# A change to a kernel

A Trainium2 kernel in raw Bass. Each change is traced through the code before it is run; then its result is given, and at the end why.

## The inputs

From the reference program:

~~~python
D_MODEL = 1024
BATCH = 1
SEQ = 256
DEPTH = 1
MOBA_HEADS = 8
MOBA_HEAD_DIM = 64
MOBA_BLOCK = 256
MOBA_TOPK = 3
MOBA_Q_CHUNK = 64
RG_WIDTH = D_MODEL
RG_BLOCKS = 16
RG_BLOCK_DIM = RG_WIDTH // RG_BLOCKS
RG_CONV = 4
RG_C = 8.0
RG_A_MIN = 0.9
RG_A_MAX = 0.999
DIFF_HEADS = 4
DIFF_HEAD_DIM = 64
DIFF_Q_BLOCK = 128
D_FF = 2816
FFN_CONV = 3
N_BRANCHES = 3
RMS_EPS = 1e-6
MOBA_WIDTH = MOBA_HEADS * MOBA_HEAD_DIM
DIFF_QK_WIDTH = DIFF_HEADS * 2 * DIFF_HEAD_DIM
DIFF_V_WIDTH = DIFF_HEADS * 2 * DIFF_HEAD_DIM
IN_WIDTHS = (MOBA_WIDTH, MOBA_WIDTH, MOBA_WIDTH, DIFF_QK_WIDTH, DIFF_QK_WIDTH, DIFF_V_WIDTH, RG_WIDTH, RG_WIDTH, N_BRANCHES * D_MODEL)
IN_COLS = sum(IN_WIDTHS)
_first_inputs = first_inputs
_narrow_inputs = first_inputs
DEPTH_2 = 2
POOL_WINDOWS = (2, 4, 8, 16)
N_POOL_GROUPS = 4
POOL_GROUP_DIM = D_MODEL // 16
POOL_WIDTH = N_POOL_GROUPS * POOL_GROUP_DIM
HEAD_DIM = 64
N_Q_HEADS = D_MODEL // 128
N_KV_HEADS = 2
GROUP = N_Q_HEADS // N_KV_HEADS
def setup_inputs(seed=0):
    out = dict(first_inputs(seed))
    for name, value in second_inputs(seed + 1).items():
        if name != "x":
            out[name + "_2"] = value
    return out
def setup_inputs(seed=0):
    import zlib
    import numpy as np
    out = dict(_drawn_inputs(seed))
    spreads = {}
    factors = {'pool_scale_2': 3.643, 'attn_sinks_2': 8.0}
    for name, (base, spread) in spreads.items():
        noise = np.random.default_rng([zlib.crc32(name.encode()), seed]).standard_normal(out[name].shape)
        drawn = base * np.exp(spread * noise) if base else spread * noise
        out[name] = jnp.asarray(drawn.astype(out[name].dtype))
    for name, factor in factors.items():
        out[name] = (out[name] * factor).astype(out[name].dtype)
    return out
~~~

## The kernel

This version passes the check below. Parts that the changes do not touch are left out, as marked.

~~~python
import math
from contextlib import ExitStack
import numpy as np
import concourse.bass as bass
from concourse import mybir
P = 128
S = 256
DM = 1024
KT = DM // P
HD = 64
FF = 2816
FT = FF // P
UPT = 2 * FT
NQT = S // P
LAYERS2 = 2
MOBA_H, DIFF_H = 8, 4
ALPHA = (2 * LAYERS2) ** 0.25
# ... lines 18 to 36 left out
def unit_table():
# ... lines 38 to 51 left out
    for l in range(LAYERS2):
        start[f"win2{l}"] = len(units)
        units += [(f"w_win2{l}" if kind == "in" else f"w_merge2{l}", t, 0, 8) for kind, t in PLAN2]
        phase(f"wout2{l}", f"w_out2{l}", KT, (8,))
        phase(f"up2{l}", f"w_up2{l}", UPT, (8,))
        phase(f"down2{l}", f"w_down2{l}", KT, DOWN_PARTS)
    return units, start
UNITS, START = unit_table()
FFNS = ("1", "20", "21")
COLS = {}
def _columns():
# ... lines 63 to 67 left out
    for l in range(LAYERS2):
# ... lines 69 to 98 left out
def schedule():
# ... lines 100 to 136 left out
    for l in range(LAYERS2):
        b = START[f"win2{l}"]
# ... lines 139 to 159 left out
def build(nc, args, out):
# ... lines 161 to 163 left out
    with ctx:
        def sb(name, shape, dt=f32, stack=ctx):
            return stack.enter_context(nc.sbuf_tensor(name, shape, dt))
        def sem(name):
            return ctx.enter_context(nc.semaphore(name))
        raw = sb("raw", [P, RING, 8 * P])
        whi = sb("whi", [P, RING, 8 * P], r32)
        wlo = sb("wlo", [P, RING, 8 * P], r32)
        aligned = sb("aligned", [P, 6, S], r32)
        sb("line_x", [P, 112])
        shifted = sb("shifted", [P, 2 * (KT + 16) - 6, S], r32)
# ... lines 175 to 182 left out
        def first_pair(part):
            at = 14 + 14 * part
            return shifted[:, at:at + 2, :]
        xhi, xlo = tiles_of(KT, (0,)), tiles_of(KT, (0,))
        yhi, ylo = tiles_of(16, (2, 8)), tiles_of(16, (2, 8))
        x = sb("x", [P, KT, S])
        rgw = sb("rgw", [P, 2 * KT, P])
        poolw = sb("poolw", [P, 2 * LAYERS2, P])
# ... lines 191 to 196 stand in the diff
        vec = sb("vec", [P, NCOLS])
        prob = sb("prob", [P, 4, 3 * P])
        probT = sb("probT", [P, 2, 3 * P])
        table = sb("table", [P, 2, 3 * P])
        rope_cs = sb("rope_cs", [P, 2, S])
        tmp = sb("tmp", [P, 4, S])
        acc = sb("acc", [P, 2, S])
        stats = sb("stats", [P, 10])
        small = sb("small", [P, 104])
        sb("line_u", [P, 8])
        with ExitStack() as one:
            u1 = sb("u1", [P, 72, S], stack=one)
        with ExitStack() as two:
            u2 = sb("u2", [P, 44, S], stack=two)
        fhi = sb("fhi", [P, FT, S], r32)
        flo = sb("flo", [P, FT, S], r32)
        dev = sb("dev", [P, KT, S])
        ugate = sb("ugate", [P, 3, S])
        uval = sb("uval", [P, 3, S])
        fprod = sb("fprod", [P, 3, S])
        var_rows, mean_rows = fprod[:, 0, :], fprod[:, 2, :]
        shift_rows = acc[:, 0, :]
        pads = sb("pads", [P, 4, 2, 16 + S])
        zpad = sb("zpad", [P, 2, 2 + S])
# ... lines 221 to 226 left out
        HBG, SPN = 64, 96
        DECAY, ROOT = GATE1 + KT, GATE1 + 2 * KT
        def col(name, i=0, n=1):
            a = COLS[name] + i
            return vec[:, a:a + n]
        def cst(name, n):
            return const[:, CONST[name]:CONST[name] + n]
        ident, swap = cst("ident", P), cst("swap", P)
# ... lines 235 to 241 stand in the diff
        load_x = [sem(f"load_x{i}") for i in range(KT // 2)]
# ... lines 243 to 249 stand in the diff
        tabled = sem("tabled")
        vt_turned, vt_read = sem("vt_turned"), sem("vt_read")
        misc_done, misc_read = sem("misc_done"), sem("misc_read")
        squared, dve_squared, summed, logged, inverted = (
            sem(n) for n in ("squared", "dve_squared", "summed", "logged", "inverted"))
        normed_dve, normed_act, x_hi, x_lo, x_lo_pool = (sem(n) for n in ("normed_dve", "normed_act", "x_hi", "x_lo", "x_lo_pool"))
        res_new = sem("res_new")
        shift_ready, shift_copied, x_shifted, dev_squared, scaled = (
            sem(n) for n in ("shift_ready", "shift_copied", "x_shifted", "dev_squared", "scaled"))
        added_q, added_d = sem("added_q"), sem("added_d")
        dev_summed, mean_ready, var_ready, recentred, recentred_dve, mean_squared, x_kept = (
            sem(n) for n in ("dev_summed", "mean_ready", "var_ready", "recentred", "recentred_dve", "mean_squared", "x_kept"))
        rg_tanh, rg_in, rg_root, rg_hidden, rg_hi, rg_lo, rg_gelu = (
            sem(n) for n in ("rg_tanh", "rg_in", "rg_root", "rg_hidden", "rg_hi", "rg_lo", "rg_gelu"))
        rg_mixed, rg_driven, rg_state, soft_ready = sem("rg_mixed"), sem("rg_driven"), sem("rg_state"), sem("soft_ready")
        conv_start, tap1, conv_done = sem("conv_start"), sem("tap1"), sem("conv_done")
        gelued, product, f_hi, f_lo = sem("gelued"), sem("product"), sem("f_hi"), sem("f_lo")
        branch_read, merged, m_hi, m_lo = sem("branch_read"), sem("merged"), sem("m_hi"), sem("m_lo")
        diff_sq, diff_sum, diff_root, diff_inverse, diff_diag, diff_spread, diff_y, diff_hi, diff_lo = (
            sem(n) for n in ("diff_sq", "diff_sum", "diff_root", "diff_inverse", "diff_diag", "diff_spread", "diff_y", "diff_hi", "diff_lo"))
        copied = sem("copied")
        angles, sines, roped, lam_exp, prep = sem("angles"), sem("sines"), sem("roped"), sem("lam_exp"), sem("prep")
        pooled, pool_y, pool_hi, pool_lo = sem("pooled"), sem("pool_y"), sem("pool_hi"), sem("pool_lo")
        gconv, gconv_hi, gconv_lo = sem("gconv"), sem("gconv_hi"), sem("gconv_lo")
        stored = sem("stored")
        block = ctx.enter_context(nc.Block())
        def wait(eng, s, base, it=0, per=0):
# ... lines 277 to 281 left out
        def repeat(eng, name, count, per, body, peel_first=False):
            rounds = count // per
            lo, hi = (1 if peel_first else 0), rounds - 1
            n0 = START[name]
# ... lines 286 to 301 left out
        def score_bank(j):
            return (ps_score, ps_stat)[j % 2]
        def diff_bank(h):
            return (ps_misc, ps_out, ps_score, ps_stat)[h]
# ... lines 306 to 341 left out
        for l in range(LAYERS2):
            for kind, _ in PLAN2:
                results(f"win2{l}", 1, copied if kind == "in" else branch_read)
            results(f"wout2{l}", KT, res_new)
            results(f"up2{l}", UPT, conv_done)
# ... lines 347 to 354 left out
        def branch_bank(r, which, t):
            return unit_bank[r % 3][:, which * S:(which + 1) * S] if which < 2 else (ps_stat, ps_misc)[t % 2][:, S:2 * S]
        def branch_part(base, t, branch):
            if branch == 0:
                return merged_tile(base, t)
            return tmp[:, 2 * (t % 2) + branch - 1, :]
# ... lines 361 to 364 left out
        def gate_tile(l, branch, t):
            return u1[:, GATE1 + branch * KT + t, :] if l is None else u2[:, GATE2 + branch * KT + t, :]
# ... lines 367 to 373 left out
        LNI = {"ln10": 0, "ln20": 1, "ln11": 2, "ln21": 3}
# ... lines 375 to 380 left out
        for n in NORMS:
            for t in range(KT):
                if n not in LNI:
# ... lines 384 to 386 left out
                if n != NORMS[-1]:
                    LOW[n, t] = tell(x_lo_pool if n not in LNI and t in POOL_LOW else x_lo)
        def square_slot(which, t):
            return t % 2 if which[:3] == "ln2" and 1 <= t <= 4 else t % 4
        @block.sync
        def _(sp):
# ... lines 393 to 417 left out
            for l in range(LAYERS2):
                for n in range(START[f"win2{l}"], START[f"wout2{l}"]):
                    load(n)
                loads(f"wout2{l}", KT, 3)
                loads(f"up2{l}", UPT, 6)
                loads(f"down2{l}", DOWN, 6)
            for t in range(KT):
                sp.wait_ge(*NORMED["ln21", t])
                sp.dma_start(out[:, t, :], x[:, t, :]).then_inc(stored, 16)
            sp.wait_ge(stored, 16 * KT)
        @block.gpsimd
        def _(pool):
            count = [0]
            def link(ins):
                count[0] += 1
# ... lines 433 to 438 stand in the diff
                    if j == 0:
                        pool.wait_ge(load_const, 16)
                    wait(pool, logits, j - 1)
                    pool.tensor_scalar(table[:, j % 2, :], cst("alibi", 3 * P), 2.0 ** -slope, None, ALU.mult).then_inc(tabled, 1)
            def shift_x(which, t, it=0):
                pool.tensor_tensor(tile(x, t, it, 1), tile(x, t, it, 1), as_tile(shift_rows), ALU.add).then_inc(x_shifted, 1)
            def step_shift_x(l, t):
                which = f"ln1{l}"
                if t == 0:
                    pool.wait_ge(shift_copied, LNI[which] + 1)
# ... lines 449 to 452 left out
                    else:
                        pool.wait_ge(x_kept, KT * LNI["ln20"] + KT)
                pool.wait_ge(copied, copies_before(l) + 19 + t)
                shift_x(which, t)
            def step_pool_sums(l):
                link(pool.memset(pads[:, :, :, 0:16], 0.0))
                pool.wait_ge(copied, copies_before(l) + 8)
                for i in range(3):
                    w = 2 ** i
                    link(pool.tensor_tensor(pads[:, i + 1, :, 2 * w - 1:16 + S], pads[:, i, :, 2 * w - 1:16 + S],
                                            pads[:, i, :, w - 1:16 + S - w], ALU.add))
                s16 = u2[64:128, 41, :]
                link(pool.tensor_tensor(s16, pads[64:128, 3, 1, 16:16 + S], pads[64:128, 3, 1, 8:8 + S], ALU.add))
# ... lines 466 to 471 left out
                pool.tensor_tensor(u2[:, 39:41, :], u2[:, 39:41, :], pads[:, 0, :, 16:16 + S], ALU.subtract).then_inc(pooled, 1)
            def step_rg_input(t):
# ... lines 474 to 477 left out
                pool.tensor_scalar(decay, decay, -1.0, 1.0, ALU.mult, ALU.add).then_inc(rg_driven, 1)
# ... lines 479 to 494 left out
            def ffn(f, name, which=None):
                def low(t, it=0):
                    wait(pool, f_hi, FT * f + t + 1, it, 3)
                    pool.tensor_tensor(tile(flo, t, it, 3), tile(fprod, t % 3), tile(fhi, t, it, 3).bitcast(f32), ALU.subtract) \
                        .then_inc(f_lo, 1)
                def body(n, i, it):
# ... lines 501 to 509 left out
                    if which is not None and i % 6 == 5:
                        if i == 5 and isinstance(it, int):
                            pool.wait_ge(shift_copied, LNI[which] + 1)
                            pool.wait_ge(x_kept, KT * LNI[which])
                        shift_x(which, i // 6, it)
                repeat(pool, name, UPT, 6, body, peel_first=True)
                if which is not None:
                    shift_x(which, KT - 1)
                low(FT - 1)
            def merge(base, units):
                for t in range(KT):
                    m = merged_tile(base, t)
                    for branch in (2, 1):
                        done = units * t + (1 if units == 2 and branch == 2 else units)
                        pool.wait_ge(branch_read, BRANCH_BASE[base] + done)
                        ins = pool.tensor_tensor(m, m, branch_part(base, t, branch), ALU.add)
# ... lines 526 to 529 left out
            def add_tile(t, sums, one, other, done, base):
                if t == 1:
                    pool.tensor_tensor(acc[:, sums, :], other, one, ALU.add).then_inc(done, 1)
                elif t > 1:
                    pool.wait_ge(done, base + t - 1)
                    pool.tensor_tensor(acc[:, sums, :], acc[:, sums, :], one, ALU.add).then_inc(done, 1)
            def low_parts(which, src):
                for t in POOL_LOW:
                    pool.wait_ge(*NORMED[which, t])
                    pool.wait_ge(x_hi, XHI[which] + t + 1)
                    pool.tensor_tensor(xlo[t], src[:, t, :], xhi[t].bitcast(f32), ALU.subtract).then_inc(x_lo_pool, 1)
            def add_squares(which):
                for t in range(FIRST_SUMMED if which == "mix" else KT - 1):
# ... lines 543 to 546 left out
                    add_tile(t, 0, dev[:, t, :], dev[:, 0, :], added_q, ACCQ[which])
            def layer_norm(which):
                i = LNI[which]
                for t in range(KT - 1):
                    pool.wait_ge(res_new, RES[which] + t + 1)
                    add_tile(t, 1, dev[:, t, :], dev[:, 0, :], added_d, (KT - 2) * i)
                    pool.wait_ge(dev_squared, KT * i + t + 1)
                    add_tile(t, 0, tmp[:, square_slot(which, t), :], tmp[:, 0, :], added_q, ACCQ[which])
                pool.wait_ge(mean_ready, i + 1)
# ... lines 556 to 562 stand in the diff
                    pool.tensor_scalar(x[:, t, :], dev[:, t, :], col(which[:3] + "_b" + which[3], t), None, ALU.add).then_inc(x_kept, 1)
            add_squares("mix")
            low_parts("mix", dev)
            for n in range(WIN1):
                steps(n)
            merge(0, 2)
            add_squares("ffn")
            low_parts("ffn", dev)
            ffn(0, "up1")
            add_squares("final")
            low_parts("final", x)
            for l in range(LAYERS2):
                for n in range(START[f"win2{l}"], START[f"wout2{l}"]):
                    steps(n)
                merge(KT * (1 + l), 1)
                layer_norm(f"ln1{l}")
                keep(f"ln1{l}")
                ffn(1 + l, f"up2{l}", f"ln2{l}")
                layer_norm(f"ln2{l}")
                if l < LAYERS2 - 1:
                    keep(f"ln2{l}")
        @block.scalar
        def _(act):
            def hi_part(n, it=0, per=0):
                if n >= len(UNITS):
                    return
                blocks = UNITS[n][3]
                wait(act, arrived[n % RING], 16 * (n // RING + 1), it, 16 * per // RING)
                wait(act, unit_done, n - RING + 1, it, per)
# ... lines 592 to 597 stand in the diff
                    act.wait_ge(summed, SUM[which])
                    src, scale = square_sums, 1.0 / DM
                act.activation(var_rows, src, ACT.Ln, scale=scale, bias=eps_col(eps)).then_inc(logged, 1)
                act.wait_ge(logged, SUM[which])
                act.activation(inverse_rows, var_rows, ACT.Exp, scale=-0.5).then_inc(inverted, 1)
            def load_log():
                act.add_instruction(mybir.InstLoadActFuncSet(name=nc.get_next_instruction_name(), act_func_set_id=LN_AND_EXP))
            def eps_col(eps):
                return small[:, 92:93] if eps == RMS_EPS else small[:, 93:94]
            def shift_copy(which):
                act.wait_ge(shift_ready, LNI[which] + 1)
                act.activation(shift_rows, shift_sum, ACT.Copy, scale=-1.0 / P).then_inc(shift_copied, 1)
            def norm_shift(which, last):
                for t in range(KT):
                    act.wait_ge(scaled, KT * LNI[which] + t + 1)
                    act.activation(x[:, t, :] if last else xhi[t], dev[:, t, :], ACT.Identity, bias=col(which[:3] + "_b" + which[3], t)) \
                        .then_inc(normed_act if last else x_hi, 1)
                    if t == 3 and which in NEXT:
                        shift_copy(NEXT[which])
            def norm_hi(which, src, after={}):
                for t in range(KT):
                    if t in after:
                        hi_part(after[t])
                    act.wait_ge(*NORMED[which, t])
                    act.activation(xhi[t], src[:, t, :], ACT.Copy).then_inc(x_hi, 1)
                    if t == 3 and which in NEXT:
                        shift_copy(NEXT[which])
            act.wait_ge(ones_set, 1)
            act.activation(ones_hi[:], ones[:], ACT.Copy).then_inc(ones_copied, 1)
            act.wait_ge(prep, 1)
            load_log()
            for t in range(0, KT, 2):
                act.wait_ge(load_x[t // 2], 16)
                act.activation(dev[:, t, :], x[:, t, :], ACT.Square).then_inc(squared, 1)
            norm_inverse("mix", RMS_EPS)
            hi_part(0)
            norm_hi("mix", dev, {3: 1})
            hi_part(2)
# ... lines 636 to 639 left out
            def step_prepare_sines():
                act.wait_ge(angles, 1)
                act.activation(rope_cs[:, 1, :], tmp[:, 0, :], ACT.Sin).then_inc(sines, 1)
                act.activation(rope_cs[:, 0, :], tmp[:, 0, :], ACT.Sin, scale=0.5).then_inc(sines, 1)
            def step_turn_v(which, half):
                u = MISC[("turn_v", which, half)]
                act.wait_ge(misc_done, u + 1)
                act.activation((va, vc)[which][:, half, :], ps_misc[:], ACT.Copy).then_inc(misc_read, 1)
            def step_turn_v2(l):
                u = MISC[("turn_v2", l)]
                act.wait_ge(misc_done, u + 1)
                act.activation(u2[:, VT2, :], ps_misc[:, 0:S], ACT.Copy).then_inc(misc_read, 1)
# ... lines 652 to 663 left out
            def step_weights(w):
                act.wait_ge(turned, w + 1)
                wait(act, valued, w - 1)
                act.activation(probT[:, w % 2, :], ps_turn[:, 0:3 * P], ACT.Copy).then_inc(turn_read, 1)
            def step_values(w):
                act.wait_ge(valued, w + (1 if 8 <= w < 12 else 2))
                if w < 8:
                    act.activation(yhi[w // 2], ps_out[:, 0:S], ACT.Copy).then_inc(out_hi, 1)
                elif w < 12:
                    h = w - 8
                    act.activation(u1[:, KC + h, :], ps_out[:, 0:S], ACT.Square).then_inc(diff_sq, 1)
                    act.activation(u1[:, QC + h, :], ps_out[:, 0:S], ACT.Copy).then_inc(out_read, 1)
                else:
                    act.activation(yhi[2 + ((w - 12) % 8) // 2], ps_out[:, 0:S], ACT.Copy).then_inc(out_hi, 1)
            def step_diff_sums():
                act.wait_ge(diff_sum, 1)
                act.activation(stats[:, 0:2 * DIFF_H], ps_turn[:, 0:2 * DIFF_H], ACT.Sqrt, scale=1.0 / P, bias=eps_col(RMS_EPS)) \
                    .then_inc(diff_root, 1)
            def step_diff_norm(h):
                act.wait_ge(diff_y, h + 1)
                act.activation(yhi[12 + h], u1[:, QC + h, :], ACT.Copy).then_inc(diff_hi, 1)
            def step_rg_gates(t):
# ... lines 686 to 688 left out
                act.activation(tmp[:, t % 2, :], ps_misc[:, 0:S], ACT.Tanh, scale=0.5, bias=small[:, HBA + t:HBA + t + 1]).then_inc(rg_tanh, 1)
                act.activation(tmp[:, 2 + t % 2, :], ps_misc[:, S:2 * S], ACT.Tanh, scale=0.5, bias=small[:, HBX + t:HBX + t + 1]).then_inc(misc_read, 1)
# ... lines 691 to 693 left out
                act.activation(u1[:, ROOT + t, :], tmp[:, t % 2, :], ACT.Tanh, scale=small[:, SP2 + t:SP2 + t + 1],
                               bias=small[:, SP2 + t:SP2 + t + 1]).then_inc(rg_tanh, 1)
                act.activation(u1[:, DECAY + t, :], tmp[:, t % 2, :], ACT.Exp, scale=small[:, SPN + t:SPN + t + 1],
# ... lines 697 to 703 left out
            def step_rg_split(t):
                act.wait_ge(rg_hidden, t + 1)
                act.activation(yhi[4 + t], u1[:, XR + t, :], ACT.Copy).then_inc(rg_hi, 1)
            def step_pool_mix(l):
                act.wait_ge(misc_done, MISC[("pool_mix", l)] + 1)
                for t in range(2):
                    act.activation(u2[:, 39 + t, :], ps_misc[:, t * S:(t + 1) * S], ACT.Copy, scale=col(f"pool_scale{l}", t)).then_inc(
# ... lines 711 to 713 left out
                act.activation(first_pair(0), u2[:, 39:41, :], ACT.Copy).then_inc(pool_hi, 1)
            def step_gated_conv(l, t):
                act.wait_ge(gconv, 2 * l + t + 1)
                act.activation(yhi[6 + t], u2[:, XC + t, :], ACT.Copy).then_inc(gconv_hi, 1)
# ... lines 718 to 721 left out
            def steps(n, last):
# ... lines 723 to 726 left out
                if n < last:
                    hi_part(n + 3)
# ... lines 729 to 731 left out
            for n in range(WIN1):
# ... lines 733 to 739 left out
                elif place < GATE1:
                    act.activation(u1[:, place, :], ps, ACT.Copy).then_inc(copied, 1)
# ... lines 742 to 749 left out
            def merged_hi(base, t):
                act.wait_ge(merged, base + t + 1)
                act.activation(split_of(base)[0][t], merged_tile(base, t), ACT.Copy, scale=0.5).then_inc(m_hi, 1)
            def merge(first, per_tile, base):
                for t in range(KT + 1):
                    if t < KT:
                        for u in range(per_tile):
                            hi_part(first + per_tile * t + u + 2)
# ... lines 758 to 761 left out
            merge(START["merge1"], 2, 0)
            def square(which, t, it=0):
                if which not in LNI:
                    wait(act, res_new, RES[which] + t + 1, it, 2)
                    act.activation(tile(dev, t, it, 2), tile(x, t, it, 2), ACT.Square).then_inc(squared, 1)
# ... lines 767 to 771 left out
                else:
                    slot = square_slot(which, t)
                    if t >= 4 and (which[:3] == "ln1" or t == 5):
                        act.wait_ge(added_q, ACCQ[which] + t - (3 if which[:3] == "ln1" else 2))
                act.activation(as_tile(tmp[:, slot, :]), tile(dev, t, it, 2), ACT.Square).then_inc(dev_squared, 1)
            def wout(first, which, begun=0):
                for t in range(KT):
                    if t >= begun:
                        hi_part(first + t + 2)
# ... lines 781 to 785 left out
            def down(name, which):
                def body(n, i, it):
                    if i or not isinstance(it, int):
                        hi_part(n + 2, it, 6)
                    if which in LNI and i % 3 == 0 and not (isinstance(it, int) and i == 0):
                        square(which, i // 3 - 1, it)
                    if which not in LNI and i % 3 == 1 and not (isinstance(it, int) and i < 6):
# ... lines 793 to 799 left out
                if which not in LNI:
                    square(which, KT - 2)
                square(which, KT - 1)
            def ffn(f, name, cols, silu):
                def high(t, it=0):
                    wait(act, product, FT * f + t + 1, it, 3)
                    act.activation(tile(fhi, t, it, 3), tile(fprod, t % 3), ACT.Copy).then_inc(f_hi, 1)
                def body(n, i, it):
# ... lines 808 to 811 left out
                    if silu:
                        act.activation(dst, ps, ACT.Copy, scale=tap(cols, 3, 2, i, it)).then_inc(conv_start, 1)
# ... lines 814 to 816 left out
                    hi_part(n + 3, it, 6)
# ... lines 818 to 824 left out
            wout(START["wout1"], "ffn")
            norm_inverse("ffn", RMS_EPS)
            hi_part(START["up1"] + 2)
            norm_hi("ffn", dev)
# ... lines 829 to 831 left out
            hi_part(START["win20"] + 2)
            norm_hi("final", x)
            for l in range(LAYERS2):
                first = START[f"win2{l}"]
                waiting = None
                for p, (kind, t) in enumerate(PLAN2):
                    n = first + p
                    if kind == "in":
                        act.wait_ge(unit_done, n + 1)
                        ps = bank_of(RESULT[f"win2{l}"] + p)[:, 0:S]
                        dst = pads[:, 0, t - 6, 16:16 + S] if t in (6, 7) else u2[:, t, :]
                        if t < 14:
                            act.activation(dst, ps, ACT.Copy).then_inc(copied, 1)
                        else:
                            act.activation(dst, ps, ACT.Tanh, scale=0.5).then_inc(copied, 1)
                    steps(n, first + MIX2)
                    if waiting is not None:
                        merged_hi(KT * (1 + l), waiting)
                    waiting = t if kind == "merge" else None
                merged_hi(KT * (1 + l), KT - 1)
                wout(START[f"wout2{l}"], f"ln1{l}", 1)
                hi_part(START[f"up2{l}"] + 2)
                norm_inverse(f"ln1{l}", LN_EPS)
                norm_shift(f"ln1{l}", False)
                ffn(1 + l, f"up2{l}", f"ffn_2{l}", True)
                down(f"down2{l}", f"ln2{l}")
                if l < LAYERS2 - 1:
                    hi_part(START[f"win2{l + 1}"] + 2)
                norm_inverse(f"ln2{l}", LN_EPS)
                norm_shift(f"ln2{l}", l == LAYERS2 - 1)
        @block.tensor
        def _(pe):
            def product_of(ps, slot, block, hi, lo, first, last):
                w = slice(block * P, (block + 1) * P)
                pe.matmul(ps, whi[:, slot, w], hi, start=first, stop=False)
                pe.matmul(ps, whi[:, slot, w], lo, start=False, stop=False)
                return pe.matmul(ps, wlo[:, slot, w], hi, start=False, stop=last)
            def begin(n, result, it=0, per=0, rper=0, banks=3):
                wait(pe, split_lo, n + 1, it, per)
                if result is not None and result >= banks:
                    ahead = 0 if isinstance(it, int) else rper
                    done, count = FREE[result - banks + ahead]
                    wait(pe, done, count - ahead, it, rper)
            def warm(count, result):
                for _ in range(count):
                    pe.matmul(bank_of(result)[:, S:S + P], ones[:], ones[:], start=True, stop=True)
# ... lines 878 to 881 left out
            def ramp(n, result, ready, order=TOGETHER, split=(xhi, xlo), shift=False):
                hi, lo = split
                met = [0, 0]
                for u, k in order:
# ... lines 886 to 893 left out
                    if shift and (u, k) == (1, 0):
                        pe.matmul(shift_sum, ones_hi[:], hi[0], start=True, stop=True).then_inc(shift_ready, 1)
            def plain(n, result, ps, it=0, per=0, rper=0, ready=None, split=(xhi, xlo)):
                hi, lo = split
                begin(n, result, it, per, rper)
                for k in range(KT):
                    if ready is not None:
# ... lines 901 to 905 left out
            def token_sums(dst, sources):
                for i, (src, ready, count) in enumerate(sources):
                    pe.wait_ge(ready, count)
                    mm = pe.matmul(dst, ones[:], src, start=(i == 0), stop=(i == len(sources) - 1))
                return mm
            def rms(which, result):
                released(result)
                warm(2, result)
                sources = [(acc[:, 0, :], added_q, ACCQ[which] + KT - 2), (dev[:, KT - 1, :], squared, SQ[which] + KT)]
                token_sums(square_sums, sources).then_inc(summed, 1)
                warm(9, result)
            def first_rms(which):
                warm(18, 0)
                mm = token_sums(square_sums, [(dev[:, KT - 2, :], squared, KT // 2), (dev[:, KT - 1, :], dve_squared, KT // 2),
                                              (acc[:, 0, :], added_q, FIRST_SUMMED - 1)])
                mm.then_inc(summed, 1)
                warm(10, 0)
# ... lines 923 to 936 stand in the diff
                u = MISC[("turn_v", which, half)]
                pe.wait_ge(copied, COPIED1[(VA, VC)[which] + 3])
                wait(pe, misc_read, u)
                for t in range(4):
                    mm = pe.transpose(ps_misc[:, t * P:(t + 1) * P], u1[:, (VA, VC)[which] + t, half * P:(half + 1) * P], ident)
                mm.then_inc(misc_done, 1)
            def step_turn_v2(l):
                u = MISC[("turn_v2", l)]
                pe.wait_ge(copied, copies_before(l) + 2)
                wait(pe, misc_read, u)
                for half in range(NQT):
                    mm = pe.transpose(ps_misc[:, half * P:(half + 1) * P], u2[:, V2, half * P:(half + 1) * P], ident)
                mm.then_inc(misc_done, 1)
            def step_rope(l, i):
# ... lines 951 to 954 left out
                pe.matmul(ps_misc[:, 0:S], swap, u2[:, tile, :], start=True, stop=True).then_inc(misc_done, 1)
# ... lines 956 to 970 left out
            def step_weights(w):
# ... lines 972 to 974 left out
                for i in range(3):
                    mm = pe.transpose(ps_turn[:, i * P:(i + 1) * P], prob[:, s, i * P:(i + 1) * P], ident)
# ... lines 977 to 998 left out
            def step_diff_sums():
                pe.wait_ge(diff_sq, DIFF_H)
                for h in range(DIFF_H):
                    for half in range(NQT):
                        mm = pe.matmul(ps_turn[:, 2 * h + half:2 * h + half + 1], u1[:, KC + h, half * P:half * P + P], ones[:, 0:1],
                                       start=True, stop=True, skip_group_check=True)
                mm.then_inc(diff_sum, 1)
            def step_diff_spread(h):
                pe.wait_ge(diff_diag, h + 1)
                pe.matmul(diff_bank(h)[:, 0:S], ones[:], u1[:, VC + h, :], start=True, stop=True).then_inc(diff_spread, 1)
            def step_rg_gates(t):
# ... lines 1010 to 1014 left out
                for g in range(2):
                    mm = pe.matmul(ps_misc[:, g * S:(g + 1) * S], rgw[:, g * KT + t, :], u1[:, XR + t, :], start=True, stop=True,
                                   skip_group_check=True)
                mm.then_inc(misc_done, 1)
            def step_pool_mix(l):
# ... lines 1020 to 1022 left out
                for t in range(2):
                    mm = pe.matmul(ps_misc[:, t * S:(t + 1) * S], poolw[:, 2 * l + t, :], u2[:, 39 + t, :], start=True, stop=True,
# ... lines 1025 to 1051 left out
            def wout(name, base, which):
                split = split_of(base)
                ramp(START[name], RESULT[name], [(m_lo, base + k + 1) for k in range(KT)], split=split)
                for t in range(2, KT):
                    r = RESULT[name] + t
                    plain(START[name] + t, r, bank_of(r)[:, 0:S], split=split)
# ... lines 1058 to 1066 left out
            def down(name, f, which):
                def body(n, i, it):
# ... lines 1069 to 1073 left out
                    if i in (2, 4) and isinstance(it, int) and it == 0:
                        product_of(ps_turn[:, 0:S], n % RING, 0, xhi[0], xlo[0], True, True)
# ... lines 1076 to 1080 left out
            pe.wait_ge(ones_set, 1)
            pe.wait_ge(ones_copied, 1)
# ... lines 1083 to 1090 left out
            merge(START["merge1"], RESULT["merge1"], [[(0, 4), (12, 4)], [(4, 8)]],
# ... lines 1092 to 1097 left out
            for l in range(LAYERS2):
                name = f"win2{l}"
                ramp(START[name], RESULT[name], lows("ln20" if l else "final"), shift=True)
                for p, (kind, t) in enumerate(PLAN2):
                    n, r = START[name] + p, RESULT[name] + p
# ... lines 1103 to 1108 left out
                wout(f"wout2{l}", KT * (1 + l), f"ln1{l}")
                layer_norm(f"ln1{l}", RESULT[f"up2{l}"])
                up(f"up2{l}", f"ln1{l}")
                down(f"down2{l}", 1 + l, f"ln2{l}")
                layer_norm(f"ln2{l}", RESULT[f"down2{l}"] + KT)
        @block.vector
        def _(dve):
# ... lines 1116 to 1120 left out
            def lo_part(n, it=0, per=0):
# ... lines 1122 to 1125 left out
                dve.tensor_tensor(wlo[:, n % RING, w], raw[:, n % RING, w], whi[:, n % RING, w].bitcast(f32), ALU.subtract) \
                    .then_inc(split_lo, 1)
            def low(dst, src, hi, done):
                dve.tensor_tensor(dst, src, hi.bitcast(f32), ALU.subtract).then_inc(done, 1)
# ... lines 1130 to 1135 left out
            def rms(which, gain, dst, between={}):
                dve.wait_ge(inverted, SUM[which])
                for s in range(KT + 2):
                    if s in between:
                        lo_part(between[s])
                    if s < KT:
                        dve.scalar_tensor_tensor(dst[:, s, :], x[:, s, :], col(gain, s), inverse_rows, ALU.mult, ALU.mult) \
                            .then_inc(normed_dve, 1)
                    if s >= 2:
                        low_part(which, s - 2, dst)
# ... lines 1146 to 1159 stand in the diff
                    if s < KT:
                        if s < RECENTRED_BY_DVE:
                            dve.wait_ge(recentred_dve, RECENTRED_BY_DVE * i + s + 1)
                        else:
                            dve.wait_ge(recentred, (KT - RECENTRED_BY_DVE) * i + s + 1 - RECENTRED_BY_DVE)
                        dve.scalar_tensor_tensor(dev[:, s, :], dev[:, s, :], col(g, s), inverse_rows, ALU.mult, ALU.mult).then_inc(scaled, 1)
                    t = s - 2
                    if t >= 0 and not last:
                        dve.wait_ge(x_hi, XHI[which] + t + 1)
                        dve.scalar_tensor_tensor(xlo[t], dev[:, t, :], col(b, t), xhi[t].bitcast(f32), ALU.add, ALU.subtract) \
# ... lines 1170 to 1172 left out
            for t in range(1, KT, 2):
                dve.wait_ge(load_x[t // 2], 16)
                dve.tensor_tensor(dev[:, t, :], x[:, t, :], x[:, t, :], ALU.mult).then_inc(dve_squared, 1)
            dve.wait_ge(load_vec, 16)
            dve.wait_ge(load_ident, 16)
            rms("mix", "norm_mix_g", dev, {2: 0, 6: 1})
            lo_part(2)
            neg, z, z2, poly = (soft[:, i, :] for i in range(4))
            def step_prepare_scalars():
# ... lines 1182 to 1184 left out
                for i in range(2):
                    link(dve.tensor_tensor_reduce(out=lamdot[:], in0=col(f"lq{i + 1}", 0, HD), in1=col(f"lk{i + 1}", 0, HD), scale=1.0,
                                                  scalar=0.0, op0=ALU.mult, op1=ALU.add, accum_out=small[:, LAMS + i:LAMS + i + 1]))
                link(dve.tensor_scalar(neg, col("rg_lambda", 0, KT), -1.0, None, ALU.mult))
                dve.tensor_tensor(small[:, SP2:SP2 + KT], neg, col("rg_lambda", 0, KT), ALU.max).then_inc(prep, 1)
            def step_prepare_turns():
                dve.wait_ge(load_pos, 16)
                dve.wait_ge(load_const, 16)
                link(dve.tensor_copy(tmp[:, 1, :], ipos[:]))
                link(dve.tensor_scalar(tmp[:, 0, :], tmp[:, 1, :], cst("freq", 1), None, ALU.mult))
                link(dve.tensor_scalar(tmp[:, 1, :], tmp[:, 0, :], 1.0 / (2 * math.pi), None, ALU.mult))
                link(dve.tensor_scalar(tmp[:, 1, :], tmp[:, 1, :], ROUND, None, ALU.add))
                link(dve.tensor_scalar(tmp[:, 1, :], tmp[:, 1, :], -ROUND, None, ALU.add))
            def step_prepare_angles():
                for part in TWO_PI:
                    link(dve.scalar_tensor_tensor(tmp[:, 0, :], tmp[:, 1, :], -part, tmp[:, 0, :], ALU.mult, ALU.add))
                dve.tensor_scalar(tmp[:, 0, :], tmp[:, 0, :], PI32, -PI32, ALU.min, ALU.max).then_inc(angles, 1)
            def step_prepare_series():
                dve.wait_ge(lam_exp, 2)
                y = small[:, SP2:SP2 + KT]
                link(dve.tensor_scalar(z, y, 2.0, None, ALU.add))
# ... lines 1206 to 1208 left out
                link(dve.tensor_scalar(poly, z2, 1.0 / 15, 1.0 / 13, ALU.mult, ALU.add))
                terms(11)
            def terms(*ds):
                for d in ds:
                    link(dve.tensor_tensor(poly, poly, z2, ALU.mult))
                    link(dve.tensor_scalar(poly, poly, 1.0 / d, None, ALU.add))
            def step_prepare_sum():
                terms(9, 7, 5, 3)
            def step_prepare_softplus():
# ... lines 1218 to 1220 left out
                link(dve.scalar_tensor_tensor(small[:, SP2:SP2 + KT], poly, 4.0, neg, ALU.mult, ALU.add))
                link(dve.tensor_scalar(small[:, SPN:SPN + KT], small[:, SP2:SP2 + KT], -2.0, None, ALU.mult))
                link(dve.tensor_tensor(small[:, NLAM:NLAM + 1], small[:, LAMS + 3:LAMS + 4], small[:, LAMS + 2:LAMS + 3], ALU.subtract))
                dve.tensor_scalar(small[:, NLAM:NLAM + 1], small[:, NLAM:NLAM + 1], -LAM_INIT, None, ALU.add).then_inc(soft_ready, 1)
                dve.wait_ge(soft_ready, 1)
            def step_prepare_cosines():
                dve.wait_ge(sines, 2)
                link(dve.tensor_tensor(rope_cs[:, 0, :], rope_cs[:, 0, :], rope_cs[:, 0, :], ALU.mult))
                link(dve.tensor_scalar(rope_cs[:, 0, :], rope_cs[:, 0, :], -2.0, 1.0, ALU.mult, ALU.add))
                dve.memset(small[:, 91:92], 0.0).then_inc(prep, 1)
            def step_scores(pair):
                for j in (2 * pair, 2 * pair + 1):
# ... lines 1233 to 1235 left out
                    if slope is not None:
# ... lines 1237 to 1243 left out
                    for q, (a, b) in enumerate(((0, P), (P, 3 * P))):
                        r = dve.tensor_tensor_reduce(out=prob[:, s, a:b], in0=score_bank(j)[:, a:b], in1=tab[:, a:b], scale=HD ** -0.5,
                                                     scalar=-3.0e38, op0=ALU.add, op1=ALU.max, accum_out=neg_max[:, q:q + 1])
                    link(r)
                    if slope is not None:
# ... lines 1249 to 1251 left out
            def step_weights(w):
                js = score_heads(w)
                dve.wait_ge(expd, js[-1] + 1)
                for j in js:
                    s = j % 4
                    total = small[:, ROWSUM + 2 * s:ROWSUM + 2 * s + 2]
                    if w >= 12:
                        link(dve.tensor_tensor(total, total, small[:, SINK + 2 * s:SINK + 2 * s + 2], ALU.add))
# ... lines 1260 to 1266 left out
                for q, a, b in ranges:
                    r = dve.tensor_scalar(prob[:, s, a:b], prob[:, s, a:b], small[:, RECIP + 2 * s + q:RECIP + 2 * s + q + 1], None, ALU.mult)
                    if len(js) == 2:
                        link(r)
                        r = dve.scalar_tensor_tensor(prob[:, s, a:b], prob[:, s1, a:b], r1[:, q:q + 1], prob[:, s, a:b], ALU.mult, ALU.add)
# ... lines 1272 to 1289 left out
            def step_rg_gates(t):
                dve.wait_ge(misc_read, MISC[("rg_gates", t)] + 1)
                xr, decay = u1[:, XR + t, :], u1[:, DECAY + t, :]
                dve.scalar_tensor_tensor(xr, tmp[:, 2 + t % 2, :], 1.0, xr, ALU.add, ALU.mult).then_inc(rg_mixed, 1)
                dve.wait_ge(rg_mixed, t + 1)
                dve.wait_ge(rg_tanh, 3 * t + 3)
                link(dve.scalar_tensor_tensor(xr, decay, 1.0, xr, ALU.add, ALU.mult))
                dve.scalar_tensor_tensor(decay, decay, 1.0, u1[:, ROOT + t, :], ALU.add, ALU.mult).then_inc(rg_in, 1)
            def step_rg_scan(t):
                dve.wait_ge(rg_driven, t + 1)
                dve.tensor_tensor_scan(u1[:, ROOT + t, :], u1[:, DECAY + t, :], u1[:, XR + t, :], 0.0, ALU.mult, ALU.add).then_inc(rg_state, 1)
# ... lines 1301 to 1303 left out
            def step_rope(l, i):
# ... lines 1305 to 1307 left out
                dve.tensor_tensor(tmp[:, 3, :], ps_misc[:, 0:S], rope_cs[:, 1, :], ALU.mult).then_inc(misc_read, 1)
                link(dve.tensor_tensor(t, t, rope_cs[:, 0, :], ALU.mult))
                dve.wait_ge(misc_read, MISC[("rope", l, i)] + 1)
                dve.tensor_tensor(t, t, tmp[:, 3, :], ALU.add).then_inc(roped, 1)
            def step_pool_mix(l):
                dve.wait_ge(pool_hi, l + 1)
                dve.tensor_tensor(first_pair(1), u2[:, 39:41, :], first_pair(0).bitcast(f32), ALU.subtract).then_inc(pool_lo, 1)
            def step_gated_conv(l, t):
# ... lines 1316 to 1321 left out
                for k in (1, 0):
                    link(dve.scalar_tensor_tensor(y, z[:, k:k + S], col(f"conv{l}", 3 * t + k), y, ALU.mult, ALU.add))
# ... lines 1324 to 1332 left out
            def steps(n, last):
# ... lines 1334 to 1339 left out
                if n < last:
# ... lines 1341 to 1344 left out
            def merged_lo(base, t):
                dve.wait_ge(m_hi, base + t + 1)
                hi, lo = split_of(base)
                dve.scalar_tensor_tensor(lo[t], merged_tile(base, t), 0.5, hi[t].bitcast(f32), ALU.mult,
                                         ALU.subtract).then_inc(m_lo, 1)
            def gated(l, n, r, t, branches, base):
# ... lines 1351 to 1354 left out
                for which, branch in enumerate(branches):
                    ins = dve.scalar_tensor_tensor(branch_part(base, t, branch), gate_tile(l, branch, t), 1.0,
                                                   branch_bank(r, which, t), ALU.add, ALU.mult)
# ... lines 1358 to 1368 left out
            def residual(name, t, n, alpha, bank, which, it=0, per=0, tiles=0):
                dst = dev if which in LNI else x
                wait(dve, unit_done, n + 1, it, per)
                dve.scalar_tensor_tensor(tile(dst, t, it, tiles), tile(x, t, it, tiles), alpha, as_tile(bank[:, 0:S]), ALU.mult, ALU.add) \
                    .then_inc(res_new, 1)
            def wout(name, which, alpha, begun=0):
                if which in LNI:
                    dve.wait_ge(x_shifted, KT * (LNI[which] + 1))
                for t in range(KT):
                    if t >= begun:
                        lo_part(START[name] + t + 2)
                    residual(name, t, START[name] + t, alpha, bank_of(RESULT[name] + t), which)
            def up(f, name, cols, width):
                def body(n, i, it):
# ... lines 1383 to 1387 left out
                    dve.scalar_tensor_tensor(dst[:, 1:], ps[:, 0:S - 1], tap(cols, width, 1, i, it), dst[:, 1:], ALU.mult, ALU.add) \
                        .then_inc(tap1, 1)
                    wait(dve, tap1, q - KT + 1, it, 6)
                    dve.scalar_tensor_tensor(dst[:, 2:], ps[:, 0:S - 2], tap(cols, width, 0, i, it), dst[:, 2:], ALU.mult, ALU.add) \
                        .then_inc(conv_done, 1)
                repeat(dve, name, UPT, 6, body, peel_first=True)
            def down(name, which, alpha):
                if which in LNI:
                    dve.wait_ge(x_shifted, KT * (LNI[which] + 1))
# ... lines 1397 to 1409 left out
            for n in range(WIN1):
                if 24 <= PLAN1[n] < 32:
# ... lines 1412 to 1414 left out
                    for back in (1, 2):
                        link(dve.scalar_tensor_tensor(xr[:, back:], ps[:, 0:S - back], col("rg_conv", 5 * t + 3 - back), xr[:, back:],
                                                      ALU.mult, ALU.add))
# ... lines 1418 to 1426 left out
            for l in range(LAYERS2):
                lo_part(START[f"win2{l}"] + 2)
                waiting, base = None, KT * (1 + l)
                for p, (kind, t) in enumerate(PLAN2):
# ... lines 1431 to 1434 left out
                    if waiting is not None:
# ... lines 1436 to 1527 left out
~~~

## The check

Each version is built for the chip and then run in the instruction-level simulator with its race detector on. The run must end, and the outputs must be finite and agree with the reference within bounds. A version can fail by a data race, a semaphore race, a deadlock, NaN or inf, wrong values, a read of memory that it has not written, or a refusal by the build. The simulator fills memory that was never written with NaN and refuses most reads of bytes that still belong to an earlier tile. The race detector takes semaphore waits and drains, with what follows from them, as order. Queue order serves between TensorE's matmuls and transposes, except in the row-tile case below; on another engine it does not order a compute instruction's write after an earlier compute instruction's read, whatever the distance. It also counts as data races, when nothing orders them, two engines on one PSUM bank and 32-partition quadrant, reads included; two matmuls from different row tiles of one tiling mode into one bank and quadrant; and two Pool instructions in which different Q7 cores both read or both write the same 16 partitions, the cores being counted from each operand's start partition. A wait on an engine's compute instruction covers its earlier compute instructions. Most reads of SBUF or PSUM bytes last written under another tensor's name are refused, padding included.

## Change 1, to the kernel above

~~~diff
--- before.py
+++ after.py
@@ -191,6 +191,7 @@
         const = sb("const", [P, NCONST])
         ones = sb("ones", [P, P])
         ones_hi = sb("ones_hi", [P, P], r32)
+        share = sb("share", [P, P])
         ipos = sb("ipos", [P, S], i32)
         soft = sb("soft", [P, 5, KT])
         lamdot = sb("lamdot", [P, HD])
@@ -235,7 +236,7 @@
         bank = [ctx.enter_context(nc.psum_tensor(f"bank{i}", [P, 512], f32)) for i in range(8)]
         unit_bank = bank[0:3]
         ps_score, ps_turn, ps_out, ps_stat, ps_misc = bank[3:8]
-        square_sums, dev_sums, shift_sum = ps_misc[:, 0:S], ps_score[:, 0:S], ps_turn[:, 0:S]
+        square_sums, dev_mean, shift_sum = ps_misc[:, 0:S], ps_score[:, 0:S], ps_turn[:, 0:S]
         inverse_rows = ps_out[:, 0:S]
         load_vec, load_const, load_rg, load_pos, load_ident = (
             sem(n) for n in ("load_vec", "load_const", "load_rg", "load_pos", "load_ident"))
@@ -243,7 +244,7 @@
         arrived = [sem(f"arrived{i}") for i in range(RING)]
         split_hi, split_lo = sem("split_hi"), sem("split_lo")
         unit_done = sem("unit_done")
-        ones_set, ones_copied = sem("ones_set"), sem("ones_copied")
+        ones_set, ones_copied, share_set = sem("ones_set"), sem("ones_copied"), sem("share_set")
         dve_chain, act_chain, pool_chain = sem("dve_chain"), sem("act_chain"), sem("pool_chain")
         scored, logits, expd, weighted, turned, turn_read, valued, out_hi, out_read = (
             sem(n) for n in ("scored", "logits", "expd", "weighted", "turned", "turn_read", "valued", "out_hi", "out_read"))
@@ -433,6 +434,7 @@
                 ins.then_inc(pool_chain, 1)
                 pool.wait_ge(pool_chain, count[0])
             pool.memset(ones[:], 1.0).then_inc(ones_set, 1)
+            pool.memset(share[:], 1.0 / DM).then_inc(share_set, 1)
             def step_table(pair):
                 for j in (2 * pair, 2 * pair + 1):
                     slope = head(j)[5]
@@ -556,7 +558,7 @@
                 for t in range(RECENTRED_BY_DVE, KT):
                     if t == KT - 1:
                         pool.wait_ge(dev_squared, KT * (i + 1))
-                    pool.tensor_tensor(dev[:, t, :], dev[:, t, :], mean_rows, ALU.add).then_inc(recentred, 1)
+                    pool.tensor_tensor(dev[:, t, :], dev[:, t, :], mean_rows, ALU.subtract).then_inc(recentred, 1)
             def keep(which):
                 for t in range(KT):
                     pool.wait_ge(scaled, KT * LNI[which] + t + 1)
@@ -592,6 +594,8 @@
                 act.activation(whi[:, n % RING, 0:blocks * P], raw[:, n % RING, 0:blocks * P], ACT.Copy).then_inc(split_hi, 1)
             def norm_inverse(which, eps):
                 if which in LNI:
+                    act.wait_ge(dev_summed, LNI[which] + 1)
+                    act.activation(var_rows, dev_mean, ACT.Square).then_inc(mean_squared, 1)
                     act.wait_ge(var_ready, LNI[which] + 1)
                     src, scale = var_rows, 1.0
                 else:
@@ -923,14 +927,15 @@
             def layer_norm(which, result):
                 i = LNI[which]
                 released(result)
+                pe.wait_ge(share_set, 1)
                 pe.wait_ge(added_d, (KT - 2) * (i + 1))
-                pe.matmul(dev_sums, ones[:], acc[:, 1, :], start=True, stop=False)
+                pe.matmul(dev_mean, share[:], acc[:, 1, :], start=True, stop=False)
                 pe.wait_ge(added_q, ACCQ[which] + KT - 2)
-                pe.matmul(square_sums, ones[:], acc[:, 0, :], start=True, stop=False)
+                pe.matmul(square_sums, share[:], acc[:, 0, :], start=True, stop=False)
                 pe.wait_ge(res_new, RES[which] + KT)
-                pe.matmul(dev_sums, ones[:], dev[:, KT - 1, :], start=False, stop=True).then_inc(dev_summed, 1)
+                pe.matmul(dev_mean, share[:], dev[:, KT - 1, :], start=False, stop=True).then_inc(dev_summed, 1)
                 pe.wait_ge(dev_squared, KT * (i + 1))
-                pe.matmul(square_sums, ones[:], tmp[:, 3, :], start=False, stop=True).then_inc(summed, 1)
+                pe.matmul(square_sums, share[:], tmp[:, 3, :], start=False, stop=True).then_inc(summed, 1)
                 if which != NORMS[-1]:
                     warm(16, result)
             def step_turn_v(which, half):
@@ -1146,14 +1151,12 @@
             def layer_norm(which, last):
                 i = LNI[which]
                 dve.wait_ge(dev_summed, i + 1)
-                dve.tensor_scalar(mean_rows, dev_sums, -1.0 / DM, None, ALU.mult).then_inc(mean_ready, 1)
-                dve.wait_ge(mean_ready, i + 1)
-                dve.tensor_tensor(var_rows, mean_rows, mean_rows, ALU.mult).then_inc(mean_squared, 1)
+                dve.tensor_copy(mean_rows, dev_mean).then_inc(mean_ready, 1)
                 dve.wait_ge(mean_squared, i + 1)
                 dve.wait_ge(summed, SUM[which])
-                dve.scalar_tensor_tensor(var_rows, square_sums, 1.0 / DM, var_rows, ALU.mult, ALU.subtract).then_inc(var_ready, 1)
+                dve.tensor_tensor(var_rows, square_sums, var_rows, ALU.subtract).then_inc(var_ready, 1)
                 for t in range(RECENTRED_BY_DVE):
-                    dve.tensor_tensor(dev[:, t, :], dev[:, t, :], mean_rows, ALU.add).then_inc(recentred_dve, 1)
+                    dve.tensor_tensor(dev[:, t, :], dev[:, t, :], dev_mean, ALU.subtract).then_inc(recentred_dve, 1)
                 dve.wait_ge(inverted, SUM[which])
                 g, b = which[:3] + "_g" + which[3], which[:3] + "_b" + which[3]
                 for s in range(KT + 2):
~~~

### Trace

1. The diff, hunk by hunk.
- Adds SBUF tensor `share`, [128, 128] fp32.
- Renames `dev_sums` to `dev_mean`, still `ps_score[:, 0:S]`, that is `bank[3]`, columns 0 to 255.
- Adds semaphore `share_set`.
- GpSimd: `pool.memset(share[:], 1.0 / DM)` increments `share_set`.
- GpSimd `layer_norm`: `dev + mean_rows` becomes `dev - mean_rows`.
- ScalarE `norm_inverse`: waits on `dev_summed`, reads `dev_mean`, writes its square to `var_rows` (`fprod[:, 0, :]`), increments `mean_squared`.
- TensorE `layer_norm`: waits on `share_set`; four matmuls use `share` in place of `ones`, into bank 3 (`dev_mean`) and bank 7 (`square_sums`).
- VectorE `layer_norm`: `mean_rows` becomes a copy of `dev_mean`; the wait on `mean_ready` and the squaring go; the variance is a plain subtract; the recentring reads `dev_mean` from PSUM.

2. Is `share` written before it is read? GpSimd writes all of it in one memset, and TensorE runs `pe.wait_ge(share_set, 1)` before its first matmul on `share`. `share_set` has a single increment, so one event alone can meet the wait. The neighbouring `pool.memset(ones[:], 1.0)` writes a different tensor. Growth is 128 × 4 = 512 bytes per partition; the space total cannot be formed, since the lines with `RING`, `NCONST` and `NCOLS` are left out. The write is ordered before the read.

3. Do the values still agree? With `share` equal to 1/1024, a power of two, the matmul sums over 128 partitions give the mean directly in `dev_mean` and the mean of squares in `square_sums`. Before, `mean_rows` held minus the mean and was added; now it holds plus the mean and both engines subtract. `var_rows` becomes mean of squares minus squared mean, as before. The `rms` path still uses `ones[:]` through `token_sums` with `scale = 1.0 / DM`. The arithmetic is unchanged apart from where the square is taken.

4. Are the new operands legal? ScalarE may read PSUM, and `ACT.Square` is already used on `ps_out`. `dve.tensor_tensor(var_rows, square_sums, var_rows, ...)` has one PSUM input, and `dve.tensor_tensor(dev[:, t, :], dev[:, t, :], dev_mean, ...)` has one as well, within the limit of one PSUM tensor input for VectorE. GpSimd reads `mean_rows` in SBUF, not PSUM. `share` has the shape and dtype of `ones`. Each operand fits its engine.

5. Semaphore counts. `LNI` gives i = 0 for `ln10`, 1 for `ln20`, 2 for `ln11`, 3 for `ln21`. TensorE increments `dev_summed` once per `layer_norm`, reaching 1, 2, 3, 4. ScalarE calls `norm_inverse` once for each of these four norms, in the same order, so `mean_squared` reaches 1, 2, 3, 4, and VectorE waits for i + 1. The chain for one norm is `dev_summed`, ScalarE square, `mean_squared`, VectorE subtract, `var_ready`, ScalarE `Ln`. TensorE's increments of `dev_summed` and `summed` wait on `added_d`, `added_q`, `res_new` and `dev_squared`; ScalarE issues the `square` calls of `wout` or `down` before `norm_inverse`, so `dev_squared` does not depend on the new wait. The waits form no cycle.

6. The removed `dve.wait_ge(mean_ready, i + 1)`. It guarded VectorE's own reads of `mean_rows`; both are gone, since the squaring moved and the recentring reads `dev_mean`. GpSimd keeps `pool.wait_ge(mean_ready, i + 1)` before its subtract. The read-after-write on `mean_rows` stays covered for the one reader left.

7. Who touches bank 3 after `dev_summed`, at i = 0 (`ln10`)? TensorE finishes
`pe.matmul(dev_mean, share[:], dev[:, KT - 1, :], start=False, stop=True).then_inc(dev_summed, 1)`, and the value becomes 1.
VectorE runs `dve.wait_ge(dev_summed, i + 1)` and then `dve.tensor_copy(mean_rows, dev_mean).then_inc(mean_ready, 1)`.
ScalarE runs `act.wait_ge(dev_summed, LNI[which] + 1)` and then `act.activation(var_rows, dev_mean, ACT.Square).then_inc(mean_squared, 1)`.
Both instructions read bank 3, columns 0 to 255, partitions 0 to 127, so all four quadrants. Does anything order one before the other? ScalarE waits on nothing else between the two quoted lines; the printed code has it wait on `mean_ready` nowhere, and `mean_ready` for this norm cannot have been reached before VectorE's copy ends. VectorE's wait on `mean_squared` stands after the copy, not before it. What ScalarE waited on earlier (`res_new`, `added_q`, the waits in `hi_part`) comes from instructions issued ahead of this copy, or from other engines that have not seen it: for `ln1` norms `hi_part(START[f"up2{l}"] + 2)` precedes `norm_inverse` and waits on `arrived` and `unit_done`. The Trainium skill, "PSUM — Partial Sum Buffer", states that two different engines on one bank and quadrant at once collide, a ScalarE read against a VectorE read included, and that the readers can receive wrong data. The check counts such a pair as a data race. Both reads hang on the same increment with no order between them, and the same holds for i = 1, 2 and 3 with `dev_summed` at 2, 3 and 4. This is an unordered pair on one PSUM bank.

8. VectorE's later reads of `dev_mean` in the recentring loop. They follow `dve.wait_ge(mean_squared, i + 1)`, which covers ScalarE's read of bank 3, so these do not meet ScalarE's square. Against TensorE's next write of bank 3 (as `score_bank` or the next `dev_mean`): VectorE waits on `recentred_dve` for each of these tiles before `scaled`, and `scaled` leads through `norm_shift` to `x_hi`. The TensorE waits that follow from there are in lines left out.

9. ScalarE's new write of `var_rows`, `fprod[:, 0, :]`. For the `ln2` norms `fprod` was last read by GpSimd's `low` and ScalarE's `high`. The write follows `dev_summed`, which follows TensorE's `down` products; their waits on `f_lo` are in lines left out. The earlier `Exp` read of `var_rows` increments `inverted`, VectorE waits on it before later `res_new` increments, and TensorE waits on `res_new` before `dev_summed`, so that write after a read is ordered. VectorE's in-place subtract follows `mean_squared`, and `Ln` follows `var_ready`.

10. Weighing. Values, operand legality, initialisation of `share` and semaphore counts hold. One fault remains from step 7: ScalarE's `Square` and VectorE's `tensor_copy` read bank 3 on all quadrants, released by the same `dev_summed` value, with no wait or drain between them. The missing order does not depend on the schedule, and it is first met at `ln10`. No printed line points to a refusal at build, and nothing fails earlier in the run. The forecast is a data race in the form of a PSUM bank conflict on `ps_score`.

Verdict before the run: it fails with a data race (chance of passing: 4 in 100).

### Result

The version failed with a data race.

~~~text
PsumBankConflict: PSUM bank conflict (core 0): Activation READ(bank3) and the earlier DVE READ(bank3) both use PSUM bank 3, partitions 0-31, and nothing orders them: the earlier instruction is DVE instruction #797 and engine Activation is only synchronized with DVE instructions through #796.
Prior Instruction I-14950 : DVE TensorCopy wait:S[dev_summed]>=1 out=[dt.float32@fprod_set+512:[[768, 128], [1, 256]]] in=[dt.float32@bank3_set:[[512, 128], [1, 256]]]  update:S[mean_ready]++1
Current Instruction I-3414 : ACT Activation wait:S[dev_summed]>=1 out=[dt.float32@fprod_set:[[768, 128], [1, 256]]] in=[dt.float32@bank3_set:[[512, 128], [1, 256]], 0, 1, 0] func=ActivationFunctionType.Square  update:S[mean_squared]++1
~~~

## Trying a fix

Step 7 of the trace found this fault. DVE instruction #797 is its `dve.tensor_copy(mean_rows, dev_mean)`, and I-3414 is ScalarE's `Square`; both wait only for `dev_summed` >= 1, and Activation knows DVE through #796. The repair makes ScalarE wait for the copy's `mean_ready` increment instead.

~~~diff
--- before.py
+++ after.py
@@ -595,5 +595,5 @@
             def norm_inverse(which, eps):
                 if which in LNI:
-                    act.wait_ge(dev_summed, LNI[which] + 1)
+                    act.wait_ge(mean_ready, LNI[which] + 1)
                     act.activation(var_rows, dev_mean, ACT.Square).then_inc(mean_squared, 1)
                     act.wait_ge(var_ready, LNI[which] + 1)
~~~

The copy waits on `dev_summed`, so `mean_ready` orders ScalarE's read after both the matmuls and the copy, in all four norms. VectorE's later reads of bank 3 already wait on `mean_squared`. Counts stay at i + 1, and the next copy follows ScalarE's wait. No cycle arises, since the copy needs nothing from the `Square`. The remaining risk is a later bank 3 write behind left-out waits, though `scaled` and `x_hi` likely order it. A pass is expected. Chance of passing: 92 in 100.

The patched version passed the check.

The run confirms that the patch gives the checker the missing order at all four norms; the patched version was not run on a chip. The patch cures the fault: the `Square` follows VectorE's copy, through `mean_ready`. It gives up only the overlap of those two reads, which the rule forbids, and every other part of the change stays. The forecast's "likely" on the next write of bank 3 rested on left-out lines; the checker raised nothing there.

## Why change 1 failed

The rule that decides the case stands in the check's text and in the Trainium skill, "PSUM — Partial Sum Buffer": two engines must not use one bank and 32-partition quadrant at once, reads included. Before the change the printed layer-norm lines had VectorE alone read `dev_sums`; it squared from `mean_rows` in SBUF.

A run on a chip would likely be harmed: that page reports an error status and wrong data for overlapping ScalarE and VectorE reads, and both reads wait for one semaphore value, so they can overlap (not run on a chip).

The trace in hindsight. Step 7 decided it, with the two reads of bank 3 and the missing wait between ScalarE and VectorE. Step 2 left the space total unformed; the result settles that the build accepted `share`. Step 8 (TensorE's next write of bank 3) and step 9 (the waits on `f_lo` before the write of `var_rows`) rested on left-out lines. The failing run stopped before it could settle them; the patched version keeps both the recentring read of `dev_mean` and ScalarE's write of `var_rows`, and the checker raised neither. In the patched version that write also follows VectorE's copy, so the pass does not test the order of step 9 without it. The trace named no second fault.

To carry over. When a change adds or moves a reader of a PSUM result to another engine, list every engine that reads or writes that bank in the same 32-partition quadrants, and check that waits or drains, with what follows from them, order each pair of accesses by two engines, in either direction. A common wait on the producer's semaphore orders each after the matmul, not against each other.
